# Two-stage transformer forward pass ending in expert-choice mixture-of-experts layers

A Trainium2 kernel in Tile, and a series of changes to it. Each change is traced through the code, then its result is given.

The kernel runs attention layers with a dense feed-forward part, then layers that route 256 tokens to 16 experts with 32 places each. Weights are streamed by DMA into tagged SBUF slots. Most projections split an operand into a rounded high part and a remainder and sum three products in PSUM. In `experts`, four experts share the four 32-row quadrants of an accumulator; `gather` builds their inputs by one-hot matmuls and `scatter` adds gated results back into `x`. ScalarE and VectorE empty the PSUM tiles, which come from three tags totalling eight banks. The framework's dependency tracking and the first-write order of each tag's slots order everything, with a few added edges, such as those around activation tables.

## The inputs

The reference program's inputs, by name, type and shape:

~~~text
x: float32 [1, 256, 1024]
c: float32 [1, 1024]
positions: int32 [1, 256]
w_ada: float32 [2, 1024, 6144]
b_ada: float32 [2, 6144]
g_norm1: float32 [2, 1024]
w_in: float32 [2, 1024, 4032]
b_in: float32 [2, 4032]
g_q_lat: float32 [2, 256]
w_uq: float32 [2, 256, 768]
g_kv_lat: float32 [2, 128]
w_ukv: float32 [2, 128, 1024]
g_q_head: float32 [2, 192]
g_k_head: float32 [2, 192]
w_branch_mla: float32 [2, 512, 1024]
w_branch_sb: float32 [2, 512, 1024]
w_out: float32 [2, 1024, 1024]
g_norm2: float32 [2, 1024]
w_up: float32 [2, 1024, 5632]
w_conv: float32 [2, 3, 5632]
b_conv: float32 [2, 5632]
w_down: float32 [2, 2816, 1024]
c_2: float32 [1, 1024]
ctx_2: float32 [1, 256, 1024]
c_ctx_2: float32 [1024]
w_ada_2: float32 [2, 1024, 6144]
b_ada_2: float32 [2, 6144]
g_mix_2: float32 [2, 1024]
g_ffn_2: float32 [2, 1024]
w_in_2: float32 [2, 1024, 6144]
qg_a_2: float32 [2, 64]
kg_a_2: float32 [2, 64]
qg_b_2: float32 [2, 64]
kg_b_2: float32 [2, 64]
sink_b_2: float32 [2, 8]
conv_w_2: float32 [2, 3, 512]
w_branch_2: float32 [2, 3, 512, 1024]
w_out_2: float32 [2, 1024, 1024]
w_router_2: float32 [2, 1024, 16]
w_e_gate_2: float32 [2, 16, 1024, 1024]
w_e_up_2: float32 [2, 16, 1024, 1024]
w_e_down_2: float32 [2, 16, 1024, 1024]
~~~

## The kernel

This version passes the check below. Parts that the changes do not touch are left out, as marked.

~~~python
import math
from contextlib import ExitStack
import numpy as np
import concourse.bass as bass
import concourse.tile as tile
from concourse import mybir
F32 = mybir.dt.float32
F32R = mybir.dt.float32r
I32 = mybir.dt.int32
AF = mybir.ActivationFunctionType
OP = mybir.AluOpType
AX = mybir.AxisListType
PSUM = bass.MemoryType.PSUM
P = 128
S = 256
D = 1024
KT = D // P
DEPTH = 2
DFF = 2816
EPS = 1e-6
NEG = -1e30
N_EXP = 16
CAP = 32
GE = 4
NW = 5
N8 = 6
GAP = 1
K4E = 2
DIRECT = [2, 0, 6, 6]
N4 = 5
NH = 3
HALVES = {"k4": ("k4", "k4"), "whl": ("wh", "wl")}
BUFS = {"k4": N4, "wh": NH, "wl": 3}
CONST_WIDTHS = [
# ... lines 35 to 39 left out
CONST_SIZE = [sum(w for _, w in g) for g in CONST_WIDTHS]
CONST_START = [sum(CONST_SIZE[:i]) for i in range(4)]
NCONST = CONST_SIZE[0] + max(CONST_SIZE[1:3])
CONST_AT = {}
# ... lines 44 to 48 left out
NFIRST = 2 * P + 5
# ... lines 50 to 88 left out
    def __init__(self, kernel, x, bank=None, proj=None):
        self.kernel, self.x, self.ps, self.bank, self.proj = kernel, x, None, bank or kernel.ad, proj
# ... lines 91 to 105 left out
    def end(self, tag):
        kn = self.kernel
        return kn.rsqrt(self.ps, S, 1.0 / D, out=kn.t([P, S], tag, 1))
class Kernel:
    def __init__(self, tc, ctx, io, out, consts):
        self.tc, self.nc, self.io, self.out = tc, tc.nc, io, out
        self.n = 0
        self.one = ctx.enter_context(tc.tile_pool(name="one", bufs=1))
        self.sb = ctx.enter_context(tc.tile_pool(name="sb", bufs=1))
        self.ps = ctx.enter_context(tc.tile_pool(name="ps", bufs=1, space=PSUM))
        self.cst = self.one.tile([P, NCONST], F32, name="cst")
        self.nc.sync.dma_start(self.cst[:, :NFIRST], consts[:, :NFIRST])
        self.consts = consts
        self.rt = self.one.tile([P, 2, S], F32, name="rope")
# ... lines 120 to 124 left out
    def const_rest(self):
        n = CONST_SIZE[0] + CONST_SIZE[1]
        self.nc.sync.dma_start(self.cst[:, NFIRST:n], self.consts[:, NFIRST:n])
    def const_second(self):
        a, n = CONST_START[2], CONST_SIZE[2]
        self.nc.sync.dma_start(self.cst[:, CONST_SIZE[0]:CONST_SIZE[0] + n], self.consts[:, a:a + n])
        a, n = CONST_START[3], CONST_SIZE[3]
        self.nc.sync.dma_start(self.rt, self.consts[:, a:a + n].rearrange("p (a b) -> p a b", a=2))
    def c(self, name):
        a, w = CONST_AT[name]
        return self.cst[:, a:a + w]
    def t(self, shape, tag, bufs, dt=F32):
        self.n += 1
        return self.sb.tile(list(shape), dt, name=f"{tag}_{self.n}", tag=tag, bufs=bufs)
    def k8(self, shape, dt=F32):
        return self.t(shape, "k8", N8, dt)
    def k4(self, shape, dt=F32):
        return self.t(shape, "k4", N4, dt)
    def k2(self, shape, dt=F32):
        return self.t(shape, "k2", 4, dt)
    def k1(self, shape, dt=F32):
        return self.t(shape, "k1", 10, dt)
    def tiny(self, shape, dt=F32):
        return self.t(shape, "tiny", 16, dt)
    def wh(self, shape, dt=F32R):
        return self.t(shape, "wh", NH, dt)
    def wl(self, shape, dt=F32R):
        return self.t(shape, "wl", 3, dt)
    def mm(self, shape=(P, 512)):
        self.n += 1
        return self.ps.tile(list(shape), F32, name=f"mm_{self.n}", tag="mm", bufs=2)
    def dd(self, shape=(P, S)):
        self.n += 1
        return self.ps.tile(list(shape), F32, name=f"dd_{self.n}", tag="dd", bufs=3)
    def acc(self, shape=(P, 512)):
        self.n += 1
        return self.ps.tile(list(shape), F32, name=f"acc_{self.n}", tag="acc", bufs=3)
    def filler(self, n):
        for _ in range(n):
            if not self.fill:
                return
            self.fill.pop(0)()
    def drain(self):
        self.filler(len(self.fill))
    def wtile(self, shape, tag):
        return self.t(shape, tag, {"w": NW, "k8": N8, "pt": 2}.get(tag, 1))
    def wload(self, src, k0, nk, c0, nc_, tag="w"):
        t = self.wtile([P, nk, nc_], tag)
        self.nc.sync.dma_start(t, src[k0 * P:(k0 + nk) * P, c0:c0 + nc_].rearrange("(k p) n -> p k n", p=P))
        return t
    def wload_pairs(self, src, k0, nk, c0, nc_):
        t = self.t([P, nk, nc_], "w", NW)
        for f in range(2):
            r = f * 256 + k0 * 64
            self.nc.sync.dma_start(t[f * 64:(f + 1) * 64],
                                   src[r:r + nk * 64, c0:c0 + nc_].rearrange("(k p) n -> p k n", p=64))
        return t
    def split(self, src, h, l):
        self.nc.scalar.copy(h, src)
        self.nc.vector.tensor_tensor(l, src, h.bitcast(F32), op=OP.subtract)
    def wsplit(self, shape, parts):
        h, l = self.wh(shape), self.wl(shape)
        for src, put in parts:
            self.split(src, put(h), put(l))
        return h, l
    def wsplit1(self, src, shape):
        return self.wsplit(shape, [(src, lambda t: t)])
    def mm3(self, ps, w, x, first=True, last=True, group=False):
        ops = []
        for k in range(len(w)):
            (wh, wl), (xh, xl) = w[k], x[k]
            ops += [(wh, xh), (wh, xl), (wl, xh)]
        for i, (a, b) in enumerate(ops):
            self.last_mm = self.nc.tensor.matmul(ps, a, b, start=first and i == 0, stop=last and i == len(ops) - 1,
                                  skip_group_check=group)
    def fm(self, ps, w, x, **kw):
        wh, wl = w
        xh, xl = x
        kn = wh.shape[1]
        self.mm3(ps, [(wh[:, k], wl[:, k]) for k in range(kn)], [(xh[:, k], xl[:, k]) for k in range(kn)], **kw)
    def use_table(self, table):
        if table == self.table:
            return
        old, self.table, self.users, self.head = self.users, table, [], None
        if table == "ln_exp":
            self.head = self.nc.scalar.preload_act_table_set("natural_log_exp_and_others")
            for i in old:
                self.order(i, self.head)
        else:
            self.before = old
    def act(self, out, in_, func, **kw):
        table = {AF.Ln: "ln_exp", AF.Exp: "ln_exp", AF.Tanh: "tanh", AF.Silu: "silu", AF.Sin: "sin"}.get(func)
        if table:
            self.use_table(table)
        i = self.nc.scalar.activation(out, in_, func, **kw)
        if table:
            if self.head is None:
                self.head = i
                for j in self.before:
                    self.order(j, i)
            else:
                self.order(self.head, i)
            self.users.append(i)
        return i
    def order(self, a, b):
        a, b = (getattr(i, "ins", i) for i in (a, b))
        self.tc.add_manual_dep(b, a.name, mybir.DependencyInfo(mybir.DependencyClass.NoSync, mybir.DependencyReason.DATA),
                               reason="table order")
    def fm2(self, jobs, x):
        xh, xl = x
        for k in range(KT):
            for ps, w in jobs:
                self.mm3(ps, [(w[0][:, k], w[1][:, k])], [(xh[:, k], xl[:, k])], first=k == 0, last=k == KT - 1)
    def rsqrt(self, ps, n, scale, shape=None, out=None):
        nc = self.nc
        big = n > 256
# ... lines 241 to 255 left out
        return out
    def to_fm(self, src_dram, dst):
        nc = self.nc
        tm = self.k8([P, 2, D])
        nc.sync.dma_start(tm, src_dram.rearrange("(t p) d -> p t d", p=P))
        for t in range(2):
            for g in range(2):
                ps = self.mm((P, 4, P))
                for i in range(4):
                    k = 4 * g + i
                    nc.tensor.transpose(ps[:, i], tm[:, t, k * P:(k + 1) * P], self.c("ident"))
                nc.vector.tensor_copy(dst[:, 4 * g:4 * g + 4, t * P:(t + 1) * P], ps)
    def rows_in(self, pieces):
        r = self.t([P, P], "rows", 1)
        for row, col, src, rows, cols in pieces:
            self.nc.sync.dma_start(r[row:row + rows, col:col + cols], src.rearrange("(r c) -> r c", c=cols))
        return r
    def rows_out(self, r, n, o):
        ps = self.mm((P, P))
        self.nc.tensor.transpose(ps[:, :n], r[:n], self.c("ident")[:n, :n])
        self.nc.vector.tensor_copy(o, ps[:, :n])
        return o
    def rows_to_cols(self, n, pieces, name):
        return self.rows_out(self.rows_in(pieces), n, self.t([P, n], name, 2))
    def silu_cols(self, names, o):
        io = self.io
        r = self.rows_in([(8 * i, 0, io[n] if n == "c_ctx_2" else io[n][0], 8, P) for i, n in enumerate(names)])
        n = 8 * len(names)
        self.act(r[:n], r[:n], AF.Silu)
        return self.rows_out(r, n, o)
    def setup(self):
        self.cc1 = self.silu_cols(["c"], self.one.tile([P, 1, KT], F32, name="cc1").rearrange("p a b -> p (a b)"))[:, None, :]
        self.cs1 = self.k1([P, KT, 32])
        self.nc.vector.tensor_copy(self.cs1, self.cc1[:, 0, :, None].to_broadcast([P, KT, 32]))
        self.cs2 = self.one.tile([P, KT, 32], F32, name="cs2")
        self.x = self.one.tile([P, KT, S], F32, name="x_res")
    def setup2(self):
        t = self.cc2 = self.one.tile([P, 2, KT], F32, name="cc2")
        self.silu_cols(["c_2", "c_ctx_2"], t.rearrange("p a b -> p (a b)"))
        for s in range(2):
            self.nc.vector.tensor_copy(self.cs2[:, :, 16 * s:16 * s + 16], t[:, s, :, None].to_broadcast([P, KT, 16]))
    def rope_tables(self):
# ... lines 298 to 316 left out
        self.act(cos, b, AF.Sin, bias=self.c("halfpi"), scale=-1.0)
    def ada(self, w, cc, cs, bias, ns, direct):
        mod = self.t([P, ns, 48], "mod", 2)
        state = {}
        def bias_add(ps, c0, nj):
            for s in range(ns):
                i = bias[0][:, c0:c0 + nj]
                o = mod[:, s, c0:c0 + nj]
                if len(ps[s].shape) == 3:
                    o, i = (a.rearrange("p (g j) -> p j g", j=4) for a in (o, i))
                self.nc.vector.tensor_tensor(o, ps[s], i, op=OP.add)
# ... lines 328 to 386 left out
    def ad(self):
        self.n += 1
        return self.ps.tile([P, 512], F32, name=f"ad_{self.n}", tag="mm", bufs=2)
    def stats(self, x, tag):
        st = Stats(self, x)
        for k in range(KT):
            st.add(k)
        return st.end(tag)
    def norm(self, x, a, b, r):
        for k in range(KT):
            h = self.k1([P, S])
            self.nc.vector.scalar_tensor_tensor(h, x[:, k], a[:, k:k + 1], r, op0=OP.mult, op1=OP.mult)
            yield k, h, b[:, k:k + 1]
    def norm_hl(self, x, a, b, r, tags=("hh", "hl")):
        nc = self.nc
        hh, hl = (self.t([P, KT, S], n, 2 if n == "pt" else 1, F32R) for n in tags)
        for k, h, bk in self.norm(x, a, b, r):
            self.act(hh[:, k], h, AF.Identity, bias=bk)
            nc.vector.scalar_tensor_tensor(hl[:, k], h, bk, hh[:, k].bitcast(F32), op0=OP.add, op1=OP.subtract)
        return hh, hl
    def scale_cols(self, g, sc):
        a = self.tiny([P, KT])
        self.nc.vector.scalar_tensor_tensor(a, sc, 1.0, g, op0=OP.add, op1=OP.mult)
        return a
    def half(self, src, n):
        a = self.tiny([P, n])
        self.nc.vector.tensor_scalar(a, src, 0.5, None, op0=OP.mult)
        return a
# ... lines 415 to 434 left out
    def first_layer(self, l, cols, mod, then, r):
# ... lines 436 to 443 left out
        def proj(w, j):
            ps = self.dd()
            self.fm(ps, self.wsplit1(w[:, :, j * P:(j + 1) * P], [P, KT, P]), h)
            return ps
# ... lines 448 to 485 left out
        qs, ks = qks[:, 0], qks[:, 1]
        def heads(dst, b0, c0):
            for cc in range(2):
                w = self.wload(w_in, 0, KT, c0 + 256 * cc, 256)
                for j in range(2):
                    ps = proj(w, j)
                    i = 2 * cc + j
                    self.act(dst[:, i], ps, AF.Identity, bias=bias(b0 + i))
                self.filler(1)
# ... lines 495 to 561 left out
        for cc in range(2):
# ... lines 563 to 566 left out
            for t in range(2):
                nc.vector.tensor_tensor(vs[:, t, b], pv[t], bv[:, b], op=OP.add)
        ym, ysb = (self.k8([P, 2, 4, S], F32R) for _ in range(2))
        for hd in range(4):
            self.mla_attention(hd, qn, qr, kn, krp, v_mla, ym)
# ... lines 572 to 574 left out
        for g in range(8):
            w = self.wload(w_in, 0, KT, 1984 + 256 * g, 256)
            for j in range(2):
                i = 2 * g + j
                ps = proj(w, j)
                self.act(gt[i // 8][:, i % 8], ps, AF.Identity, bias=gates_b[:, i:i + 1], scale=0.5)
            self.filler(1)
        for a in range(0, 8, 4):
            for t in gt:
                self.act(t[:, a:a + 4], t[:, a:a + 4], AF.Tanh)
        mh = self.t([P, KT, S], "hh", 1, F32R)
        ml = self.t([P, KT, S], "hl", 1, F32R)
        for g in range(2):
            wb = [self.wload(io[n][l], 0, 4, 512 * g, 512) for n in ("w_branch_mla", "w_branch_sb")]
            for j in range(4):
                i = 4 * g + j
                tt = []
                for b, y in ((0, ym), (1, ysb)):
                    ws = self.wsplit1(wb[b][:, :, j * P:(j + 1) * P], [P, 4, P])
                    ps = self.dd()
                    self.fm(ps, ws, (y[:, 0], y[:, 1]))
                    u = self.k1([P, S])
                    nc.vector.scalar_tensor_tensor(u, gt[b][:, i], 1.0, ps, op0=OP.add, op1=OP.mult)
                    tt.append(u)
                nc.vector.tensor_tensor(tt[0], tt[0], tt[1], op=OP.add)
                self.split(tt[0], mh[:, i], ml[:, i])
            self.filler(1)
        g1 = self.half(m[:, 16:24], KT)
# ... lines 603 to 608 left out
        return self.ffn(l, h, c2, c3, m[:, 40:48])
    def tokens(self, ps, w, hh, hl):
        for f in range(2):
            ws = self.wsplit1(w[:, 4 * f:4 * f + 4], [P, 4, w.shape[2]])
            for t in range(2):
                a = slice(t * P, (t + 1) * P)
                self.mm3(ps[t], [(hh[:, 4 * f + k, a], hl[:, 4 * f + k, a]) for k in range(4)],
                         [(ws[0][:, k], ws[1][:, k]) for k in range(4)], first=f == 0, last=f == 1)
    def out_proj(self, w_out, merged, gate, x, st, side=None):
        for g in range(4):
            w = self.wload(w_out, 0, KT, 256 * g, 256)
            for j in range(2):
                i = 2 * g + j
                ps = self.dd()
                self.fm(ps, self.wsplit1(w[:, :, j * P:(j + 1) * P], [P, KT, P]), merged)
                self.nc.vector.scalar_tensor_tensor(x[:, i], ps, gate[:, i:i + 1], x[:, i], op0=OP.mult, op1=OP.add)
                st.add(i)
                if side:
                    for _ in range(2 if i < 7 else 100):
                        next(side, None)
    def rope(self, q, n, cos, sin):
        nc = self.nc
        if n is None:
            ps = self.mm((P, S))
            o, u = self.k1([P, S]), self.k1([P, S])
            nc.tensor.matmul(ps, self.c("rot"), q, start=True, stop=True)
        else:
            ps = self.mm((P, n, S))
            o, u = self.k2([P, n, S]), self.k2([P, n, S])
            nc.tensor.matmul(ps, self.c("rot"), q, start=True, stop=True)
            cos, sin = (a[:, None, :].to_broadcast([P, n, S]) for a in (cos, sin))
        nc.vector.tensor_tensor(o, q, cos, op=OP.mult)
        nc.vector.tensor_tensor(u, ps, sin, op=OP.mult)
        nc.vector.tensor_tensor(o, o, u, op=OP.add)
        return o
    def mla_attention(self, hd, qn, qr, kn, krp, v, y):
        nc = self.nc
        sc = 192.0 ** -0.5
        ps = self.acc()
        for i, (o, n) in enumerate(((0, P), (P, S))):
            a = slice(i * P, (i + 1) * P)
            dst = ps[:, o:o + n]
            nc.tensor.matmul(dst, qn[:, hd, a], kn[:, hd, 0:n], start=True, stop=False, skip_group_check=True)
            nc.tensor.matmul(dst, qr[:, hd // 2, a], krp[:, hd, 0:n], start=False, stop=False,
                             skip_group_check=True)
            nc.tensor.matmul(ps[:, o + n - P:o + n], self.c("ident"), self.c("mask_m"), start=False, stop=True,
                             skip_group_check=True)
        mx, sm = self.tiny([P, 2]), self.tiny([P, 2])
        e = self.k2([P, 384])
        for i, (o, n) in enumerate(((0, P), (P, S))):
            nc.vector.reduce_max(mx[:, i:i + 1], ps[:, o:o + n], axis=AX.X)
        nc.vector.tensor_scalar(mx, mx, -sc, None, op0=OP.mult)
        for i, (o, n) in enumerate(((0, P), (P, S))):
            self.act(e[:, o:o + n], ps[:, o:o + n], AF.Exp, bias=mx[:, i:i + 1], scale=sc,
                                 accum_out=sm[:, i:i + 1])
        nc.vector.reciprocal(sm, sm)
        for i, (o, n) in enumerate(((0, P), (P, S))):
            nc.vector.tensor_scalar(e[:, o:o + n], e[:, o:o + n], sm[:, i:i + 1], None, op0=OP.mult)
        pt = self.mm()
        for i in range(3):
            nc.tensor.transpose(pt[:, i * P:(i + 1) * P], e[:, (0, 1, 2)[i] * P:(i + 1) * P], self.c("ident"))
        et = self.k2([P, 384])
        nc.scalar.copy(et, pt[:, :384])
        po = self.mm((P, S))
        b = slice(hd * P, (hd + 1) * P)
        nc.tensor.matmul(po, v[:, 0, b], et[:, 0:S], start=True, stop=False)
        nc.tensor.matmul(po[:, P:S], v[:, 1, b], et[:, S:384], start=False, stop=True)
        self.split(po, y[:, 0, hd], y[:, 1, hd])
    def sb_attention(self, hd, q, k, v, y):
        nc = self.nc
# ... lines 679 to 683 left out
        nc.tensor.matmul(ps[:, S:384], k[:, hd, P:S], q[:, hd, P:S], start=True, stop=True, skip_group_check=True)
        z, e, sp = (self.k2([P, 384]) for _ in range(3))
        self.act(z, ps[:, :384], AF.Copy, scale=sc)
        self.act(e, ps[:, :384], AF.Abs, scale=sc)
        self.act(e, e, AF.Exp, scale=-1.0)
        self.act(e, e, AF.Ln, bias=self.c("one"))
        nc.vector.scalar_tensor_tensor(sp, z, 0.0, e, op0=OP.max, op1=OP.add)
        nc.vector.tensor_tensor(diag(sp), diag(sp), both("keep"), op=OP.mult)
# ... lines 692 to 697 left out
        self.act(z, z, AF.Exp)
        po = self.mm((P, S))
        b = slice(hd * P, (hd + 1) * P)
        nc.tensor.matmul(po, v[:, 0, b], z[:, 0:S], start=True, stop=False)
        nc.tensor.matmul(po[:, P:S], v[:, 1, b], z[:, S:384], start=False, stop=True)
        self.split(po, y[:, 0, hd], y[:, 1, hd])
    def ffn(self, l, h, c2, c3, gate):
        nc, io = self.nc, self.io
        up, down = io["w_up"][l], io["w_down"][l]
        NT = DFF // P
        accs = [self.acc((P, 2, S)) for _ in range(3)] + [self.mm((P, 2, S))]
        late = []
        def conv(ps, i):
            o = self.k1([P, S])
            self.act(o, ps, AF.Identity, bias=c3[:, 44 + i:45 + i], scale=c3[:, i:i + 1])
            for tap, d in ((1, 1), (0, 2)):
                nc.vector.scalar_tensor_tensor(o[:, d:], ps[:, :S - d], c2[:, 44 * tap + i:44 * tap + i + 1], o[:, d:],
                                               op0=OP.mult, op1=OP.add)
            return o
        def lower(i, w, j, g):
            def go():
                ws = self.wsplit1(w[:, j].rearrange("p (m n) -> p m n", m=KT), [P, KT, P])
                for mi in range(KT):
                    self.mm3(accs[mi // 2][:, mi % 2], [(ws[0][:, mi], ws[1][:, mi])], [g],
                             first=i == 0 and mi % 2 == 0, last=i == NT - 1, group=True)
            return go
# ... lines 724 to 758 left out
    def cols2(self, l):
# ... lines 760 to 770 left out
        return c, sink, nsink
    def head_norm(self, ps, g, rot, gain):
        nc = self.nc
        sq, q = self.k1([P, S]), self.k1([P, S])
# ... lines 775 to 801 left out
    def attend(self, br, s, q, kk, vv, sinks, o):
# ... lines 803 to 806 left out
        for mt in range(4):
# ... lines 808 to 845 left out
            self.split(po, o[:, 0, mt], o[:, 1, mt])
    def mix_norm(self, s, x, mod, cols, r, tags=("hh", "hl")):
        m = mod[:, s]
        return self.norm_hl(x, self.scale_cols(cols[0][:, 48:56], m[:, 8:16]), m[:, 0:8], r, tags)
    def route_in(self, l, s, mod, cols):
        wr = self.t([P, KT, N_EXP], "wr", 2)
        self.nc.sync.dma_start(wr, self.io["w_router_2"][l].rearrange("(k p) e -> p k e", p=P))
        m = mod[:, s]
        return wr, self.scale_cols(cols[0][:, 56:64], m[:, 32:40]), m[:, 24:32]
    def mixer(self, l, s, x, mod, cols, kk, vv, h, side=None):
# ... lines 856 to 876 left out
        def proj(c0, done):
            for cc in range(2):
                w = self.wload(w_in, 0, KT, c0 + 256 * cc, 256)
                for j in range(2):
                    ps = self.dd()
                    self.fm(ps, self.wsplit1(w[:, :, j * P:(j + 1) * P], [P, KT, P]), h)
                    done(2 * cc + j, ps)
                self.filler(1)
        u, cv = self.k4([P, 4, S]), self.k4([P, 4, S])
        outs[2] = self.k8([P, 2, 4, S], F32R)
        def conv_c(j, ps):
            nc.scalar.copy(u[:, j], ps)
        def conv_x(j, ps):
            nc.vector.tensor_tensor(u[:, j], u[:, j], ps, op=OP.mult)
            tap = lambda i: c[:, 68 + 4 * i + j:69 + 4 * i + j]
            self.act(cv[:, j], u[:, j], AF.Copy, scale=tap(1))
            nc.vector.scalar_tensor_tensor(cv[:, j, 1:], u[:, j, :S - 1], tap(0), cv[:, j, 1:], op0=OP.mult, op1=OP.add)
            nc.vector.scalar_tensor_tensor(cv[:, j, :S - 1], u[:, j, 1:], tap(2), cv[:, j, :S - 1],
                                           op0=OP.mult, op1=OP.add)
        def conv_b(j, ps):
            nc.vector.tensor_tensor(cv[:, j], cv[:, j], ps, op=OP.mult)
            self.split(cv[:, j], outs[2][:, 0, j], outs[2][:, 1, j])
# ... lines 899 to 903 left out
        for n, br in enumerate((2, 0, 1)):
            for g in range(4):
# ... lines 906 to 915 left out
                for j in range(2):
                    i = 2 * g + j
                    b = slice(i % 4 * P, i % 4 * P + P)
                    ps = self.dd()
                    self.fm(ps, self.wsplit1(wo[:, :, b], [P, 4, P]), (outs[br][:, 0], outs[br][:, 1]))
                    if n == 0:
# ... lines 922 to 925 left out
                    if n == 2:
                        self.split(merged[:, i], mhl[0][:, i], mhl[1][:, i])
                self.filler(1)
        wr, a, b = route
        e = slice(32 * s, 32 * s + N_EXP)
        pc, cc = self.mm((P, 1)), self.tiny([P, 1])
        for k in range(KT):
            nc.tensor.matmul(pc[e], wr[:, k], b[:, k:k + 1], start=k == 0, stop=k == KT - 1)
# ... lines 934 to 938 left out
    def router(self, s, st, cc, tag):
        nc = self.nc
        e = slice(32 * s, 32 * s + N_EXP)
        ident = self.c("ident")
        r = st.end(tag)
        lt = self.k1([P, S])
        nc.vector.tensor_tensor(lt[e], st.pl[e], r[e], op=OP.mult)
        ps = self.mm((P, 2, N_EXP))
        for t in range(2):
            nc.tensor.matmul(ps[:, t], lt[e, t * P:(t + 1) * P], ident[e, e], start=True, stop=False)
            nc.tensor.matmul(ps[:, t], cc[e].to_broadcast([N_EXP, P]), ident[e, e], start=False, stop=True)
        mx, wide_aff = self.tiny([P, 2]), self.k1([P, 2, e.stop])
        if s:
            nc.gpsimd.memset(wide_aff, 0.0)
        aff = wide_aff[:, :, e]
        wide = lambda a: a[:, :, None].to_broadcast([P, 2, N_EXP])
        nc.vector.tensor_reduce(mx, ps, axis=AX.X, op=OP.max)
        nc.vector.tensor_tensor(aff, ps, wide(mx), op=OP.subtract)
        self.act(aff, aff, AF.Exp)
        nc.vector.tensor_reduce(mx, aff, axis=AX.X, op=OP.add)
        nc.vector.reciprocal(mx, mx)
        nc.vector.tensor_tensor(aff, aff, wide(mx), op=OP.mult)
        ps = self.mm((P, S))
        for t in range(2):
            nc.tensor.transpose(ps[:e.stop, t * P:(t + 1) * P], wide_aff[:, t], ident)
        at, sl = self.sa[e, S:2 * S], self.sa[e, 0:S]
        nc.vector.tensor_copy(at, ps[e])
        wk, m8 = self.k1([P, S])[e], self.k1([P, 32])[e]
        cur = at
        for i in range(4):
            nc.vector.max(m8[:, 8 * i:8 * i + 8], cur)
            if i < 3:
                nc.vector.match_replace(wk, m8[:, 8 * i:8 * i + 8], cur, -1.0)
                cur = wk
        thr = m8[:, 31:32]
        cat, num = (self.k2([P, 2 * S])[e] for _ in range(2))
        nc.vector.tensor_scalar(cat[:, :S], at, thr, None, op0=OP.is_gt)
        nc.vector.tensor_scalar(cat[:, S:], at, thr, None, op0=OP.is_equal)
        ones = self.c("ones")[e, 0:1].to_broadcast([N_EXP, 2 * S])
        nc.vector.tensor_tensor_scan(num, ones, cat, 0.0, op0=OP.mult, op1=OP.add)
        nc.vector.tensor_tensor(num, num, cat, op=OP.mult)
        nc.vector.tensor_tensor(sl, num[:, :S], num[:, S:], op=OP.add)
        return r
    def token_major(self):
        th, tl = (self.t([P, 2, D], n, 1, F32R) for n in ("hh", "hl"))
        ps = []
        def put(k, h):
            if k % 4 == 0:
                ps[:] = [self.acc((P, 4, P)) for _ in range(2)]
            for t in range(2):
                self.nc.tensor.transpose(ps[t][:, k % 4], h[:, t * P:(t + 1) * P], self.c("ident"))
                if k % 4 == 3:
                    a = slice(128 * (k - 3), 128 * (k + 1))
                    src = ps[t].rearrange("p a b -> p (a b)")
                    hi, full = th[:, t, a], self.k2([P, 512])
                    self.nc.scalar.copy(hi, src)
                    self.nc.scalar.copy(full, src)
                    self.nc.gpsimd.tensor_tensor(tl[:, t, a], full, hi.bitcast(F32), op=OP.subtract)
        return th, tl, put
    def again(self, x, a, b, r, put):
        for k in range(KT):
            u, h = self.k1([P, S]), self.k1([P, S])
            self.nc.gpsimd.tensor_tensor(u, x[:, k], r, op=OP.mult)
            self.act(h, u, AF.Identity, bias=b[:, k:k + 1], scale=a[:, k:k + 1])
            put(k, h)
            yield
    def gather(self, s, th, tl, xs):
        nc = self.nc
        e = slice(32 * s, 32 * s + N_EXP)
        ps = self.mm((P, 2, N_EXP))
        for t in range(2):
            nc.tensor.transpose(ps[:, t], self.sa[e, t * P:(t + 1) * P], self.c("ident")[e, e])
        st = self.k1([P, 2, N_EXP])
        nc.vector.tensor_copy(st, ps)
        hot = [self.k2([P, N_EXP, CAP], F32R) for _ in range(2)]
        for t in range(2):
            nc.vector.tensor_tensor(hot[t], self.c("iota")[:, None, :].to_broadcast([P, N_EXP, CAP]),
                                    st[:, t, :, None].to_broadcast([P, N_EXP, CAP]), op=OP.is_equal)
        yield
        for k in range(KT):
            ps = self.mm()
            a = slice(k * P, (k + 1) * P)
            for t in range(2):
                b = hot[t].rearrange("p e c -> p (e c)")
                nc.tensor.matmul(ps, th[:, t, a], b, start=t == 0, stop=False)
                nc.tensor.matmul(ps, tl[:, t, a], b, start=False, stop=t == 1)
            nc.scalar.copy(xs[k // 4][:, k % 4], ps)
            yield
    def gate_map(self, s):
        nc = self.nc
        e = slice(32 * s, 32 * s + N_EXP)
        g = self.k4([P, 4, S])
        for i in range(4):
            ps = self.mm()
            nc.tensor.matmul(ps, self.c("rep")[e, i * P:(i + 1) * P], self.sa[e], start=True, stop=True)
            u = self.k1([P, S])
            nc.scalar.copy(u, ps[:, S:])
            nc.vector.scalar_tensor_tensor(g[:, i], ps[:, :S], self.c("slot"), u, op0=OP.is_equal, op1=OP.mult)
        return g
    def expert_loads(self, l, early, ring):
        ws = [self.io[n][l] for n in ("w_e_gate_2", "w_e_up_2", "w_e_down_2")]
        todo = [(ws[which][GE * gi + e], kp, which == 2 and gi == N_EXP // GE - 1) for gi in range(N_EXP // GE)
                for which in range(3) for kp in range(4) for e in range(GE)]
        tags = early + [ring[i % len(ring)] for i in range(len(todo) - len(early))]
        self.loaded = []
        def load(t, w, kp, cols, k, n):
            if cols:
                src = w[P * k:P * (k + n), 256 * kp:256 * kp + 256]
            else:
                src = w[(2 * kp + k) * P:(2 * kp + k + n) * P]
            self.nc.sync.dma_start(t, src.rearrange("(k p) n -> p k n", p=P))
        def more(n):
            late = []
            for _ in range(min(n, len(todo))):
                w, kp, cols = todo.pop(0)
                tag = tags.pop(0)
                nk, width = (KT, 256) if cols else (2, 1024)
                if tag in HALVES:
                    parts = [self.t([P, nk // 2, width], i, BUFS[i]) for i in HALVES[tag]]
                else:
                    u = self.wtile([P, nk, width], tag)
                    parts = [u[:, :nk // 2], u[:, nk // 2:]] if cols and kp == 3 else [u]
                m = nk // len(parts)
                jobs = [(t, w, kp, cols, m * i, m) for i, t in enumerate(parts)]
                if cols and kp == 3:
                    late.append(jobs.pop())
                for job in jobs:
                    load(*job)
                self.loaded.append([t[:, i] for t in parts for i in range(m)])
            for job in late:
                load(*job)
        self.more = more
        more(len(early))
    def experts(self, l, groups, gather, done):
        nc, io = self.nc, self.io
        ns = len(groups)
        def product(which, gi, lhs):
            accs = [[self.acc(), self.acc()], [self.acc(), self.mm()]] if ns == 2 else [[self.acc(), self.acc()]]
            for kp in range(4):
                if gather and which == 0 and gi == 0:
                    for _ in range(3 if kp == 0 else 2):
                        next(gather)
                self.more(max(0, GE - len(self.loaded)))
                tiles = [self.loaded.pop(0) for _ in range(GE)]
                for s in range(ns):
                    for k in range(2):
                        for n in range(2):
                            for e in range(GE):
                                nc.tensor.matmul(accs[s][n][32 * e:32 * e + 32], lhs(s, 2 * kp + k, e),
                                                 tiles[e][k][:, 512 * n:512 * n + 512],
                                                 start=kp == 0 and k == 0, stop=kp == 3 and k == 1,
                                                 skip_group_check=True)
            return accs
        for gi in range(N_EXP // GE):
# ... lines 1093 to 1095 left out
            for s in range(ns):
                a = self.wh([P, D], F32)
                for n in range(2):
                    self.act(a[:, 512 * n:512 * n + 512], pa[s][n], AF.Silu)
                acts.append(a)
            pu = product(1, gi, pick)
            if gi == 0:
                maps = [self.gate_map(g[3]) for g in groups]
            for s in range(ns):
                tt = self.wl([P, KT, P], F32)
                for n in range(2):
                    a = acts[s][:, 512 * n:512 * n + 512]
                    nc.vector.tensor_tensor(a, a, pu[s][n], op=OP.mult)
                    ps = self.dd((P, 4, P))
                    for i in range(4):
                        nc.tensor.transpose(ps[:, i], a[:, i * P:(i + 1) * P], self.c("ident"))
                    nc.scalar.copy(tt[:, 4 * n:4 * n + 4], ps)
                actt.append(tt)
            down = lambda s, k, e: actt[s][:, k, 32 * e:32 * e + 32]
            def scatter(s, k, y):
                x, gate, _, _ = groups[s]
                ps = self.dd()
                nc.tensor.matmul(ps, y[:, k * P:(k + 1) * P], maps[s][:, gi], start=True, stop=True)
                nc.vector.scalar_tensor_tensor(x[:, k], ps, gate[:, k:k + 1], x[:, k], op0=OP.mult, op1=OP.add)
            ys = [self.k4([P, D]) for _ in range(ns)]
            if gi < N_EXP // GE - 1:
                py = product(2, gi, down)
                for s in range(ns):
                    for n in range(2):
                        nc.scalar.copy(ys[s][:, 512 * n:512 * n + 512], py[s][n])
                    for k in range(KT):
                        scatter(s, k, ys[s])
                continue
            for q in range(4):
                self.more(max(0, GE - len(self.loaded)))
                tiles = [self.loaded.pop(0) for _ in range(GE)]
                for s in range(ns):
                    ps = self.acc((P, S))
                    for k in range(KT):
                        for e in range(GE):
                            nc.tensor.matmul(ps[32 * e:32 * e + 32], down(s, k, e), tiles[e][k], start=k == 0,
                                             stop=k == KT - 1, skip_group_check=True)
                    nc.scalar.copy(ys[s][:, 256 * q:256 * q + 256], ps)
                    for k in range(2 * q, 2 * q + 2):
                        scatter(s, k, ys[s])
                    for k in range(2 * q, 2 * q + 2):
                        done(s, k)
    def second(self, n2, prep, rx, rc):
        self.const_second()
        self.sa = self.one.tile([P, 2 * S], F32, name="sa")
        for l in range(n2):
            last = l == n2 - 1
            mod, cols = prep(l)
            kk = self.k4([P, 2, 512])
            vv = self.k4([P, 4, S])
            groups, side = [], None
            if last:
                hc = self.mix_norm(1, self.xc, mod, cols, rc, ("pt", "pt"))
                h = self.mix_norm(0, self.x, mod, cols, rx)
                self.kv(l, 1, hc, cols[0], kk, vv)
                self.kv(l, 0, h, cols[0], kk, vv)
            else:
                h = self.mix_norm(1, self.xc, mod, cols, rc)
                self.kv(l, 1, h, cols[0], kk, vv)
                st = self.mixer(l, 1, self.xc, mod, cols, kk, vv, h)
                h = self.mix_norm(0, self.x, mod, cols, rx)
                self.kv(l, 0, h, cols[0], kk, vv)
                rc = self.router(1, *st, "rr")
                a, b = self.scale_cols(cols[0][:, 56:64], mod[:, 1, 32:40]), mod[:, 1, 24:32]
                xsc = []
                def side(a=a, b=b, rc=rc, xsc=xsc):
                    th, tl, put = self.token_major()
                    yield from self.again(self.xc, a, b, rc, put)
                    xsc.extend(self.k8([P, 4, N_EXP * CAP]) for _ in range(2))
                    yield from self.gather(1, th, tl, xsc)
                groups.append((self.xc, mod[:, 1, 40:48], xsc, 1))
            st = self.mixer(l, 0, self.x, mod, cols, kk, vv, h, side)
            if last:
                early, ring = ["w"] * 5 + ["k8"] * 6 + ["k4"] * K4E + ["whl"] * 3, "w k8 w k8 hh w k8 k4 w k8 hl k8 w k4 k8".split()
            else:
                early, ring = ["w"] * 5 + ["k8"] * 3 + ["k4"] * 2 + ["whl"] * 3, "w k8 w k8 hh w k8 hl w w k8 k4".split()
            self.expert_loads(l, early, ring)
            r = self.router(0, *st, "rx")
            a, b = self.scale_cols(cols[0][:, 56:64], mod[:, 0, 32:40]), mod[:, 0, 24:32]
            th, tl, put = self.token_major()
            for _ in self.again(self.x, a, b, r, put):
                pass
            xs = [self.t([P, 4, N_EXP * CAP], "pt", 2) for _ in range(2)]
            groups.append((self.x, mod[:, 0, 40:48], xs, 0))
            sts = [Stats(self, g[0], b) for g, b in zip(groups, (self.ad, self.mm))]
            tm = []
            def done(s, k):
                if not last:
                    sts[s].add(k)
                    return
                if k % 2 == 0:
                    tm[:] = [self.dd((P, 2, 2, P))]
                for t in range(2):
                    self.nc.tensor.transpose(tm[0][:, t, k % 2], self.x[:, k, t * P:(t + 1) * P], self.c("ident"))
                if k % 2:
                    o = self.k2([P, 2, S])
                    self.nc.vector.tensor_copy(o, tm[0].rearrange("p t k n -> p t (k n)"))
                    self.nc.scalar.dma_start(self.out[:, (k - 1) * P:(k + 1) * P].rearrange("(t p) n -> p t n", p=P), o)
            self.experts(l, groups, self.gather(0, th, tl, xs), done)
            if not last:
                rc, rx = sts[0].end("rr"), sts[1].end("rx")
    def store(self):
        nc = self.nc
        for t in range(2):
            tm = self.k4([P, D])
            for g in range(2):
                ps = self.mm((P, 4, P))
                for i in range(4):
                    k = 4 * g + i
                    nc.tensor.transpose(ps[:, i], self.x[:, k, t * P:(t + 1) * P], self.c("ident"))
                nc.vector.tensor_copy(tm[:, 512 * g:512 * g + 512], ps.rearrange("p a b -> p (a b)"))
            nc.sync.dma_start(self.out[t * P:(t + 1) * P], tm)
def body(tc, io, out, consts, n1=DEPTH, n2=DEPTH):
    with ExitStack() as ctx:
# ... lines 1215 to 1220 left out
        def prep(i):
            if i in done or i >= len(plans):
                return
            ns, l = plans[i]
# ... lines 1225 to 1228 left out
            if ns == 1:
                g = k.cols1(l)
                box.append(next(g)[:, 0:48])
                if i == 0:
                    k.ada_tags = ["w"] * NW + ["k8"] * (KT - NW)
                    k.filler(KT)
                    k.const_rest()
# ... lines 1236 to 1240 left out
        def begin(i):
            prep(i)
            k.drain()
            prep(i + 1)
            return done[i]
        def load_ctx():
            k.xc = k.k8([P, KT, S])
            k.to_fm(io["ctx_2"][0], k.xc)
            rc.append(k.stats(k.xc, "rr"))
# ... lines 1250 to 1261 left out
            def then(l=l):
                if l == 0:
                    prep(1)
                if l == n1 - 1 and n2:
                    load_ctx()
# ... lines 1267 to 1273 left out
_INS = ["x", "c", "positions", "w_ada", "b_ada", "g_norm1", "w_in", "b_in", "g_q_lat", "w_uq", "g_kv_lat", "w_ukv",
# ... lines 1275 to 1277 left out
def kernel(**inputs):
# ... lines 1279 to 1282 left out
    def give(name, a):
        arrays[f"in_{name}_dram"] = a
        return nc.dram_tensor(f"in_{name}_dram", a.shape, mybir.dt.from_np(a.dtype), kind="ExternalInput").ap()
# ... lines 1286 to 1288 left out
    out = nc.dram_tensor("out_0_dram", (S, D), F32, kind="ExternalOutput").ap()
# ... lines 1290 to 1294 left out
~~~

## The check

Each version is built for the chip and then run in the instruction-level simulator with its race detector on. The run must end, and the outputs must be finite and agree with the reference within bounds. A version can fail by a data race (a PSUM bank conflict among them), a semaphore race, a deadlock, NaN or inf, wrong values, a read of memory that it has not written, or a refusal by the build. The simulator fills memory that was never written with NaN and refuses most reads of bytes that still belong to an earlier tile. Tile gives a tile its slot at its first write; tiles of one tag take their slots in the order in which the code first writes them, while other ready work may be reordered; a deadlock over slots is found when the kernel is built.

## Change 1, to the kernel above

~~~diff
--- before.py
+++ after.py
@@ -1041,32 +1041,29 @@
                 for which in range(3) for kp in range(4) for e in range(GE)]
         tags = early + [ring[i % len(ring)] for i in range(len(todo) - len(early))]
         self.loaded = []
-        def load(t, w, kp, cols, k, n):
-            if cols:
-                src = w[P * k:P * (k + n), 256 * kp:256 * kp + 256]
-            else:
-                src = w[(2 * kp + k) * P:(2 * kp + k + n) * P]
-            self.nc.sync.dma_start(t, src.rearrange("(k p) n -> p k n", p=P))
         def more(n):
-            late = []
             for _ in range(min(n, len(todo))):
                 w, kp, cols = todo.pop(0)
                 tag = tags.pop(0)
-                nk, width = (KT, 256) if cols else (2, 1024)
                 if tag in HALVES:
-                    parts = [self.t([P, nk // 2, width], i, BUFS[i]) for i in HALVES[tag]]
+                    t = []
+                    for k, n in enumerate(HALVES[tag]):
+                        u = self.t([P, 1024], n, BUFS[n])
+                        if cols:
+                            u = u.rearrange("p (k n) -> p k n", k=4)
+                            src = w[512 * k:512 * k + 512, 256 * kp:256 * kp + 256].rearrange("(k p) n -> p k n", p=P)
+                            t += [u[:, i] for i in range(4)]
+                        else:
+                            src = w[(2 * kp + k) * P:(2 * kp + k + 1) * P]
+                            t.append(u)
+                        self.nc.sync.dma_start(u, src)
+                elif cols:
+                    u = self.wload(w, 0, KT, 256 * kp, 256, tag=tag)
+                    t = [u[:, k] for k in range(KT)]
                 else:
-                    u = self.wtile([P, nk, width], tag)
-                    parts = [u[:, :nk // 2], u[:, nk // 2:]] if cols and kp == 3 else [u]
-                m = nk // len(parts)
-                jobs = [(t, w, kp, cols, m * i, m) for i, t in enumerate(parts)]
-                if cols and kp == 3:
-                    late.append(jobs.pop())
-                for job in jobs:
-                    load(*job)
-                self.loaded.append([t[:, i] for t in parts for i in range(m)])
-            for job in late:
-                load(*job)
+                    u = self.wload(w, 2 * kp, 2, 0, 1024, tag=tag)
+                    t = [u[:, k] for k in range(2)]
+                self.loaded.append(t)
         self.more = more
         more(len(early))
     def experts(self, l, groups, gather, done):
@@ -1138,7 +1135,6 @@
                     nc.scalar.copy(ys[s][:, 256 * q:256 * q + 256], ps)
                     for k in range(2 * q, 2 * q + 2):
                         scatter(s, k, ys[s])
-                    for k in range(2 * q, 2 * q + 2):
                         done(s, k)
     def second(self, n2, prep, rx, rc):
         self.const_second()
@@ -1173,7 +1169,7 @@
             if last:
                 early, ring = ["w"] * 5 + ["k8"] * 6 + ["k4"] * K4E + ["whl"] * 3, "w k8 w k8 hh w k8 k4 w k8 hl k8 w k4 k8".split()
             else:
-                early, ring = ["w"] * 5 + ["k8"] * 3 + ["k4"] * 2 + ["whl"] * 3, "w k8 w k8 hh w k8 hl w w k8 k4".split()
+                early, ring = ["w"] * 5 + ["k8"] * 3 + ["k4"] + ["whl"] * 3, "w k8 w hh w k8 hl w k8 w k4".split()
             self.expert_loads(l, early, ring)
             r = self.router(0, *st, "rx")
             a, b = self.scale_cols(cols[0][:, 56:64], mod[:, 0, 32:40]), mod[:, 0, 24:32]
~~~

The change drops the deferred `late` loads and loads expert weights whole or as inlined `HALVES` pieces, shortens `early` and `ring` for layers before the last, and calls `done` after each `scatter`. Two things are to be checked: whether every slot that `early` and `ring` request comes free in first-write order, `k4` included, and whether each `self.loaded` entry lists the row blocks its matmuls index.

For layers before the last, `early` now holds 5 + 3 + 1 + 3 = 12 loads and `ring` 11 tags; each `kp` takes four. No four neighbours in `ring` need more than two `w` of five, or two `k8` of the three that `xc` and `xsc` leave. The first `hh` is load 16, coded behind the ninth `next(gather)`, which makes the last reads of `th`. In `k4`, two `maps` beside one weight pair or two `ys` fill four of five.

Only the final columns ask for more. At `q` 0 a `k4` pair, two `maps` and `ys[0]` fill five, and `ys[1]` is first written after the `s` 1 matmuls have read the pair. At `q` 2 a `k4` pair meets two `maps` and two `ys`, with one slot left. The pair's first half serves `k` 0 to 3. The `s` 1 matmuls on it fill their own `acc` tile without the second half, so they can go ahead as ready work and return the slot.

A `cols` entry lists blocks 0 to 7 in order, four per half. Other entries list `2 * kp` and `2 * kp + 1`, matching `lhs(s, 2 * kp + k, e)`. Rebinding `n` is harmless, since `range(min(n, len(todo)))` is evaluated once. Each `done` follows the last `scatter` of its column, and in the last layer `tm` and one `scatter` tile need two of the three `dd` slots.

Verdict: it passes the check.

Result: the version passed the check.

## Change 2, on top of change 1

~~~diff
--- before.py
+++ after.py
@@ -989,17 +989,12 @@
                 self.nc.tensor.transpose(ps[t][:, k % 4], h[:, t * P:(t + 1) * P], self.c("ident"))
                 if k % 4 == 3:
                     a = slice(128 * (k - 3), 128 * (k + 1))
-                    src = ps[t].rearrange("p a b -> p (a b)")
-                    hi, full = th[:, t, a], self.k2([P, 512])
-                    self.nc.scalar.copy(hi, src)
-                    self.nc.scalar.copy(full, src)
-                    self.nc.gpsimd.tensor_tensor(tl[:, t, a], full, hi.bitcast(F32), op=OP.subtract)
+                    self.split(ps[t].rearrange("p a b -> p (a b)"), th[:, t, a], tl[:, t, a])
         return th, tl, put
     def again(self, x, a, b, r, put):
-        for k in range(KT):
-            u, h = self.k1([P, S]), self.k1([P, S])
-            self.nc.gpsimd.tensor_tensor(u, x[:, k], r, op=OP.mult)
-            self.act(h, u, AF.Identity, bias=b[:, k:k + 1], scale=a[:, k:k + 1])
+        for k, h0, bk in self.norm(x, a, b, r):
+            h = self.k1([P, S])
+            self.act(h, h0, AF.Identity, bias=bk)
             put(k, h)
             yield
     def gather(self, s, th, tl, xs):
~~~

The change has `token_major` call `split` directly on the PSUM tile, without the `k2` copy and gpsimd subtraction, and has `again` take its scaled rows from `norm`. Two things are to be checked: whether `h` from `again` still equals `x` times `r` times `a` plus `b`, and whether the `acc` and `k1` slots suffice when `side` is interleaved with `out_proj`.

`norm` computes `x[:, k]` times `a[:, k:k + 1]` times `r` in one `scalar_tensor_tensor` and yields it with `b[:, k:k + 1]`. `again` adds that column with `AF.Identity` and `bias=bk`. The version it starts from multiplied by `r` first and by `a` inside the activation, so only the order of two multiplications differs.

In `split`, ScalarE copies the PSUM tile into `th`, an F32R tile, and VectorE subtracts `h.bitcast(F32)` from the same tile into `tl`. The Trainium skill's page "PSUM — Partial Sum Buffer" lets VectorE take one tensor input from PSUM, and here the other is in SBUF.

`put` takes two `acc` tiles at `k` 0 and two at `k` 4, from three slots. The `split` calls at `k` 3 are the last readers of the first pair and precede the second pair. `out_proj` writes its products to `dd`. Each step takes two `k1` tiles, `h0` and `h`, as many as `u` and `h` took; the activation and two transposes that read them are coded before the next step. No reader waits for a later first write.

Verdict: it passes the check.

Result: the version passed the check.

## Change 3, on top of change 1

~~~diff
--- before.py
+++ after.py
@@ -1041,7 +1041,14 @@
                 for which in range(3) for kp in range(4) for e in range(GE)]
         tags = early + [ring[i % len(ring)] for i in range(len(todo) - len(early))]
         self.loaded = []
+        def load(t, w, kp, cols, k, n):
+            if cols:
+                src = w[P * k:P * (k + n), 256 * kp:256 * kp + 256]
+            else:
+                src = w[(2 * kp + k) * P:(2 * kp + k + n) * P]
+            self.nc.sync.dma_start(t, src.rearrange("(k p) n -> p k n", p=P))
         def more(n):
+            late = []
             for _ in range(min(n, len(todo))):
                 w, kp, cols = todo.pop(0)
                 tag = tags.pop(0)
@@ -1135,6 +1142,7 @@
                     nc.scalar.copy(ys[s][:, 256 * q:256 * q + 256], ps)
                     for k in range(2 * q, 2 * q + 2):
                         scatter(s, k, ys[s])
+                    for k in range(2 * q, 2 * q + 2):
                         done(s, k)
     def second(self, n2, prep, rx, rc):
         self.const_second()
@@ -1169,7 +1177,7 @@
             if last:
                 early, ring = ["w"] * 5 + ["k8"] * 6 + ["k4"] * K4E + ["whl"] * 3, "w k8 w k8 hh w k8 k4 w k8 hl k8 w k4 k8".split()
             else:
-                early, ring = ["w"] * 5 + ["k8"] * 3 + ["k4"] + ["whl"] * 3, "w k8 w hh w k8 hl w k8 w k4".split()
+                early, ring = ["w"] * 5 + ["k8"] * 3 + ["k4"] * 2 + ["whl"] * 3, "w k8 w k8 hh w k8 hl w w k8 k4".split()
             self.expert_loads(l, early, ring)
             r = self.router(0, *st, "rx")
             a, b = self.scale_cols(cols[0][:, 56:64], mod[:, 0, 32:40]), mod[:, 0, 24:32]
~~~

The change adds a `load` helper and an empty `late` list to `expert_loads`, runs both `scatter` calls before the `done` calls, and gives layers before the last a second early `k4` and another `ring`. Two things are to be checked: whether the `k4` slots for weights, `maps` and `ys` come free in first-write order, and whether `more` loads every tile without calling `load`.

The new `early` has 13 loads, two of them `k4`: four half tiles in five slots, all read at `kp` 2 of the first product. The next `k4` tag is load 25, in the second product. `maps` follow that product and hold two slots. `ys` are first written by `nc.scalar.copy` after the third product's matmuls, so `maps` plus a weight pair, or plus `ys`, is four.

In the last group load 181, `q` 1, is a `k4` pair while two `maps` and two `ys` are live. Its first half takes the fifth slot. That half is read for `k` 0 to 3 by `s` 0 and `s` 1, each into its own `acc` tile, and neither read needs the second half. As ready work they finish, and the second half gets the slot. No four neighbours in the new `ring` need more than two `w` or two `k8`, and the first `hh` and `hl` are loads 18 and 21, in the second product, behind every `next(gather)`. In the last layer two `scatter` tiles and `tm` need the three `dd` slots, and each `scatter` tile is freed by its own read.

In `more`, the `HALVES` branch issues `self.nc.sync.dma_start(u, src)` for each half, and both other branches go through `wload`, which issues its own DMA. Every branch fills `t` for `self.loaded.append(t)`. `late` stays empty and `load` has no caller, so no load depends on them.

Verdict: it passes the check.

Result: the version passed the check.

## Change 4, to the kernel above

~~~diff
--- before.py
+++ after.py
@@ -629,16 +629,14 @@
     def rope(self, q, n, cos, sin):
         nc = self.nc
         if n is None:
-            ps = self.mm((P, S))
             o, u = self.k1([P, S]), self.k1([P, S])
-            nc.tensor.matmul(ps, self.c("rot"), q, start=True, stop=True)
         else:
-            ps = self.mm((P, n, S))
             o, u = self.k2([P, n, S]), self.k2([P, n, S])
-            nc.tensor.matmul(ps, self.c("rot"), q, start=True, stop=True)
             cos, sin = (a[:, None, :].to_broadcast([P, n, S]) for a in (cos, sin))
+        for a in range(0, P, 32):
+            src, dst = slice(a, a + 32), slice(a ^ 32, (a ^ 32) + 32)
+            nc.gpsimd.tensor_tensor(u[dst], q[src], sin[src], op=OP.mult)
         nc.vector.tensor_tensor(o, q, cos, op=OP.mult)
-        nc.vector.tensor_tensor(u, ps, sin, op=OP.mult)
         nc.vector.tensor_tensor(o, o, u, op=OP.add)
         return o
     def mla_attention(self, hd, qn, qr, kn, krp, v, y):
@@ -979,7 +977,11 @@
         nc.vector.tensor_tensor(num, num, cat, op=OP.mult)
         nc.vector.tensor_tensor(sl, num[:, :S], num[:, S:], op=OP.add)
         return r
-    def token_major(self):
+    def keep_warm(self, n):
+        ps = self.dd()
+        for _ in range(n):
+            self.nc.tensor.matmul(ps, self.c("ident"), self.cst[:, :S], start=True, stop=True)
+    def token_major(self, room=None):
         th, tl = (self.t([P, 2, D], n, 1, F32R) for n in ("hh", "hl"))
         ps = []
         def put(k, h):
@@ -990,7 +992,7 @@
                 if k % 4 == 3:
                     a = slice(128 * (k - 3), 128 * (k + 1))
                     src = ps[t].rearrange("p a b -> p (a b)")
-                    hi, full = th[:, t, a], self.k2([P, 512])
+                    hi, full = th[:, t, a], room[:, 2 * (k // 4) + t] if room else self.k2([P, 512])
                     self.nc.scalar.copy(hi, src)
                     self.nc.scalar.copy(full, src)
                     self.nc.gpsimd.tensor_tensor(tl[:, t, a], full, hi.bitcast(F32), op=OP.subtract)
~~~

The change replaces the `rot` matmul in `rope` by four gpsimd multiplies into swapped 32-partition blocks of `u`, and adds an uncalled `keep_warm` and an optional `room` in `token_major`. Two things are to be checked: whether `sin[src]` carries the values and signs that `rot` and `sin` gave each row of `u[dst]`, and whether gpsimd may write `u[dst]` from inputs on other partitions.

The version it starts from forms row r of `u` as row r of `ps`, the `rot` product, times `sin` at row r. The changed loop forms it as row r ^ 32 of `q` times `sin` at row r ^ 32. `rot` is no longer read in `rope`, `sin` is the same argument as before, and no other line of `rope` applies a sign.

A rotation mixes the two rows of a pair with opposite signs: one receives its partner times minus the sine, the other its partner times plus the sine. If `rot` holds that minus, both `sin` rows hold plus the sine and both halves of `u` now get the plus sign. If the rows of `sin` hold it, indexing by `src` hands the minus to the partner row, so both halves are reversed. In either layout `o` is not the rotated vector.

The second place does not decide: with every product landing in `u[dst]` exactly as written, the signs remain wrong. `keep_warm` has no caller, and without `room` `token_major` still uses `k2`. The values that `rope` returns are wrong, and attention scores built on them are wrong too.

Verdict: it gives wrong values.

Result: the version gave wrong values.

~~~text
output 0 (1, 256, 1024): relative error 1.391e+00 (under 2e-2 is asked for); farthest at (0, 87, 234): -545.9102783203125 for 672.076171875
~~~

## Change 5, on top of change 1

~~~diff
--- before.py
+++ after.py
@@ -1135,6 +1135,7 @@
                     nc.scalar.copy(ys[s][:, 256 * q:256 * q + 256], ps)
                     for k in range(2 * q, 2 * q + 2):
                         scatter(s, k, ys[s])
+                    for k in range(2 * q, 2 * q + 2):
                         done(s, k)
     def second(self, n2, prep, rx, rc):
         self.const_second()
@@ -1169,7 +1170,7 @@
             if last:
                 early, ring = ["w"] * 5 + ["k8"] * 6 + ["k4"] * K4E + ["whl"] * 3, "w k8 w k8 hh w k8 k4 w k8 hl k8 w k4 k8".split()
             else:
-                early, ring = ["w"] * 5 + ["k8"] * 3 + ["k4"] + ["whl"] * 3, "w k8 w hh w k8 hl w k8 w k4".split()
+                early, ring = ["w"] * 5 + ["k8"] * 3 + ["k4"] * 2 + ["whl"] * 3, "w k8 w k8 hh w k8 hl w w k8 k4".split()
             self.expert_loads(l, early, ring)
             r = self.router(0, *st, "rx")
             a, b = self.scale_cols(cols[0][:, 56:64], mod[:, 0, 32:40]), mod[:, 0, 24:32]
~~~

The change runs both `scatter` calls of a column quarter before its `done` calls, and gives layers before the last a second early `k4` and a longer `ring`. Two things are to be checked: whether the `k4` slots taken by weights, `maps` and `ys` come free in first-write order, and whether the tag sequence of `ring` lets each `w`, `k8`, `hh` and `hl` load follow its slot's last reader.

`early` now makes 13 loads. Its two `k4` tags are four half tiles of five, read at `kp` 2 of the first product. After that, two `maps` stay live, joined by a weight pair or by two `ys`: four slots. `ys` are first written once a product's matmuls have read its weights. The exception is `q` 1 of the last group, where a `k4` pair meets `maps` and `ys`. Its first half takes the fifth slot; the `s` 0 and `s` 1 matmuls for `k` 0 to 3 go to separate `acc` tiles and need no second half, so the slot returns and the second half loads.

One early load is left for `kp` 3, which adds three from `ring`. Later steps of four repeat `k8 hh w k8`, `hl w w k8`, `k4 w k8 w`: at most two `w` of five and two `k8` of the three beside `xc` and `xsc`. The first `hh` and `hl` loads fall in the second product, after all nine `next(gather)` steps, which contain the last reads of `th` and `tl`. Each later reuse follows matmuls written earlier. In the last layer two `scatter` tiles and `tm` need the three `dd` slots, and each `scatter` tile is freed by its own read.

Verdict: it passes the check.

Result: the version passed the check.

## Change 6, on top of change 2

~~~diff
--- before.py
+++ after.py
@@ -1130,6 +1130,7 @@
                     nc.scalar.copy(ys[s][:, 256 * q:256 * q + 256], ps)
                     for k in range(2 * q, 2 * q + 2):
                         scatter(s, k, ys[s])
+                    for k in range(2 * q, 2 * q + 2):
                         done(s, k)
     def second(self, n2, prep, rx, rc):
         self.const_second()
~~~

The change moves `done` out of the `scatter` loop into its own loop, so both columns of a quarter are scattered before either is handed to `done`. Two things are to be checked: whether the `dd` slots used by `scatter` and by `tm` in `done` come free in the new first-write order, and whether `done` reads each `x[:, k]` only after its last `scatter` update.

The `dd` tag has three slots. Per quarter in the last layer the first writes are now: `scatter` of column `2 * q`, `scatter` of column `2 * q + 1`, then `tm` at the even `done`, exactly three tiles. Each `scatter` tile is read by its own `scalar_tensor_tensor`, which needs only that tile, `gate` and `x`. `tm` is last read by the `tensor_copy` into `o` in the odd `done`, coded before the next quarter's first `scatter`. Every slot therefore returns through a reader that waits for no later `dd` tile.

`scatter(s, k, ys[s])` updates column `k` once per expert group, and this loop is in the last group, so it makes the final update. Both `done` calls follow both updates, and dependency tracking orders the transposes of `self.x[:, k, ...]`, or `sts[s].add(k)`, behind the VectorE write. The order within a pair is kept: the even call sets `tm[:]`, the odd call fills its second half, and the DMA writes columns `(k - 1) * P` to `(k + 1) * P`.

Verdict: it passes the check.

Result: the version passed the check.
